# A change to a kernel

A Trainium2 kernel in Tile. Each change is traced through the code before it is run; then its result is given, and at the end why.

## The inputs

From the reference program:

~~~python
D_MODEL = 1024
BATCH = 1
SEQ = 512
DEPTH = 2
DEC_BATCH = 8
DEC_SEQ = 4
PAST_LEN = 4096
PAGE_SIZE = 128
N_MIXERS = 2
N_GDN = (DEPTH + 1) // 2
N_SSD = DEPTH // 2
CONV_W = 4
NORM_EPS = 1e-6
GDN_HEADS = 8
GDN_DK = 128
GDN_DV = 128
GDN_QK = GDN_HEADS * GDN_DK
GDN_VW = GDN_HEADS * GDN_DV
GDN_CONV_DIM = 2 * GDN_QK + GDN_VW
GDN_IN = GDN_CONV_DIM + GDN_VW + 2 * GDN_HEADS
GDN_CHUNK = 64
SSD_EXPAND = 2
SSD_DI = SSD_EXPAND * D_MODEL
SSD_HEADDIM = 64
SSD_HEADS = SSD_DI // SSD_HEADDIM
SSD_GROUPS = 4
SSD_DSTATE = 128
SSD_CONV_DIM = SSD_DI + 2 * SSD_GROUPS * SSD_DSTATE
SSD_IN = SSD_DI + SSD_CONV_DIM + SSD_HEADS
SSD_CHUNK = 64
D_FF = ((8 * D_MODEL + 3 * 256 - 1) // (3 * 256)) * 256
kernel_name = 'hybrid_gdn_ssd_decoder_step'
F32 = jnp.float32
_drawn_inputs = setup_inputs
def setup_inputs(seed: int = 0) -> dict:
    key = jax.random.key(seed)
    ks = iter(jax.random.split(key, 40))
    def nrm(shape, scale):
        return jax.random.normal(next(ks), shape, F32) * scale
    def dt_bias_init(shape):
        dt = jnp.exp(jax.random.uniform(next(ks), shape, F32, math.log(1e-3), math.log(0.1)))
        return dt + jnp.log(-jnp.expm1(-dt))
    def a_log_init(shape):
        return jnp.log(jax.random.uniform(next(ks), shape, F32, 1.0, 16.0))
    def gain(shape):
        return 1.0 + nrm(shape, 0.02)
    return {
        'x_prompt': nrm((BATCH, SEQ, D_MODEL), 1.0),
        'x_sample': nrm((DEC_BATCH, DEC_SEQ, D_MODEL), 1.0),
        'state_gdn_S': nrm((N_GDN, DEC_BATCH, GDN_HEADS, GDN_DK, GDN_DV), 0.05),
        'state_gdn_conv': nrm((N_GDN, DEC_BATCH, CONV_W - 1, GDN_CONV_DIM), 1.0),
        'state_ssd_h': nrm((N_SSD, DEC_BATCH, SSD_HEADS, SSD_HEADDIM, SSD_DSTATE), 0.1),
        'state_ssd_conv': nrm((N_SSD, DEC_BATCH, CONV_W - 1, SSD_CONV_DIM), 1.0),
        'mix_pre_norm': gain((DEPTH, D_MODEL)),
        'mix_post_norm': gain((DEPTH, D_MODEL)),
        'ffn_pre_norm': gain((DEPTH, D_MODEL)),
        'ffn_post_norm': gain((DEPTH, D_MODEL)),
        'gdn_w_in': nrm((N_GDN, D_MODEL, GDN_IN), D_MODEL ** -0.5),
        'gdn_conv_w': nrm((N_GDN, CONV_W, GDN_CONV_DIM), CONV_W ** -0.5),
        'gdn_A_log': a_log_init((N_GDN, GDN_HEADS)),
        'gdn_dt_bias': dt_bias_init((N_GDN, GDN_HEADS)),
        'gdn_norm_w': gain((N_GDN, GDN_DV)),
        'gdn_w_out': nrm((N_GDN, GDN_VW, D_MODEL), GDN_VW ** -0.5),
        'ssd_w_in': nrm((N_SSD, D_MODEL, SSD_IN), D_MODEL ** -0.5),
        'ssd_conv_w': nrm((N_SSD, CONV_W, SSD_CONV_DIM), CONV_W ** -0.5),
        'ssd_conv_b': nrm((N_SSD, SSD_CONV_DIM), 0.02),
        'ssd_dt_bias': dt_bias_init((N_SSD, SSD_HEADS)),
        'ssd_A_log': a_log_init((N_SSD, SSD_HEADS)),
        'ssd_D': 1.0 + nrm((N_SSD, SSD_HEADS), 0.1),
        'ssd_norm_w': gain((N_SSD, SSD_DI)),
        'ssd_w_out': nrm((N_SSD, SSD_DI, D_MODEL), SSD_DI ** -0.5),
        'ffn_w_gate': nrm((DEPTH, D_MODEL, D_FF), D_MODEL ** -0.5),
        'ffn_w_up': nrm((DEPTH, D_MODEL, D_FF), D_MODEL ** -0.5),
        'ffn_w_down': nrm((DEPTH, D_FF, D_MODEL), D_FF ** -0.5),
    }
def setup_inputs(seed=0):
    import zlib
    import numpy as np
    out = dict(_drawn_inputs(seed))
    spreads = {}
    factors = {}
    for name, (base, spread) in spreads.items():
        noise = np.random.default_rng([zlib.crc32(name.encode()), seed]).standard_normal(out[name].shape)
        drawn = base * np.exp(spread * noise) if base else spread * noise
        out[name] = __import__('jax').numpy.asarray(drawn.astype(out[name].dtype))
    for name, factor in factors.items():
        out[name] = (out[name] * factor).astype(out[name].dtype)
    return out
~~~

## The kernel

This version passes the check below. Parts that the changes do not touch are left out, as marked.

~~~python
from contextlib import ExitStack
import concourse.bass as bass
from concourse import mybir
F32 = mybir.dt.float32
F32R = mybir.dt.float32r
I32 = mybir.dt.int32
AF = mybir.ActivationFunctionType
ALU = mybir.AluOpType
PSUM = bass.MemoryType.PSUM
DRAM = bass.MemoryType.DRAM
P = 128
D = 1024
KD = D // P
SEQ = 512
NB = 8
TS = 4
T = SEQ + NB * TS
H2 = T // 2
TQ = H2 // 4
# ... lines 20 to 28 stand in the diff
SLEAD = 3
FINE = 12
WIDE = 4
NH0 = 4
# ... lines 33 to 38 stand in the diff
C_SQ = 752
# ... lines 40 to 74 left out
def _program(nc, tc, io, es):
    V, S, G, PE = nc.vector, nc.scalar, nc.gpsimd, nc.tensor
# ... lines 77 to 86 left out
    def dma(out, in_):
        nc.sync.dma_start(out=out, in_=in_)
# ... lines 89 to 92 left out
    class Flow:
# ... lines 94 to 96 left out
        def start(self, gen, delay=0.0):
            self.tasks.append([self.now + delay, None, gen])
# ... lines 99 to 125 left out
        def until(self, cond):
            while not cond():
                self.pump()
                if cond():
                    break
                at = [t[0] for t in self.tasks if t[1] is None and t[0] > self.now]
                assert at, "nothing left that the wait could end"
                self.now = min(at)
        def drain(self):
            while self.tasks:
                self.pump()
                at = [t[0] for t in self.tasks if t[1] is None and t[0] > self.now]
                if at:
                    self.now = min(at)
    flow = Flow()
    class State:
        pass
    st = State()
    st.x = [None, None]
    st.xh = [None, None]
    st.xl = [None, None]
# ... lines 147 to 153 stand in the diff
        for k in range(0, KD, n):
            dma(st.x[hf][:, k:k + n], io["xT"][:, k:k + n, half(hf)])
# ... lines 156 to 166 stand in the diff
    ones = cst[:, C_ONE:C_ONE + P]
    sel = cst[:, C_SEL:C_SEL + 1]
    sely = cst[:, C_SEL + 1:C_SEL + 2]
    I4 = cst[:, C_I4:C_I4 + 32]
    sel4 = cst[:, C_SEL + 3:C_SEL + 7]
    Ub = cst[0:32, C_UB:C_UB + 32]
    Ob = cst[0:32, C_OB:C_OB + 32]
    maskS = cst[0:32, C_MS:C_MS + 32]
    bm = cst[0:96, C_BM:C_BM + 8]
    def split(hi, lo, src):
        S.activation(out=hi, in_=src, func=AF.Copy)
        V.tensor_tensor(out=lo, in0=src, in1=hi.bitcast(F32), op=ALU.subtract)
    plan, ready = [], []
    def fetch_to(n):
        while len(ready) < min(n, len(plan)):
            src = plan[len(ready)]
            k, m = src.shape[1], src.shape[2]
            r = wraw.tile([P, k, m], F32, tag="w", name="wr")
            dma(r, src)
            if m < P:
                hl = wspl.tile([P, k, 2 * m], F32R, tag="h", name="whl")
                split(hl[:, :, 0:m], hl[:, :, m:2 * m], r)
                ready.append((hl, None))
                continue
            h = wspl.tile([P, k, m], F32R, tag="h", name="wh")
            lo = wspl.tile([P, k, m], F32R, tag="l", name="wl")
            split(h, lo, r)
            ready.append((h, lo))
# ... lines 195 to 201 left out
    def product(ps, w, ah, al, first=True, last=True, k0=0):
# ... lines 203 to 226 left out
    def units(seq, kept={}):
        out, held = [], None
        for srcs, *rest in seq:
            if id(srcs) in kept:
                out.append((srcs, *rest, len(plan), kept[id(srcs)]))
                held = None
                continue
            if held != id(srcs):
                base = len(plan)
                plan.extend(pieces(srcs))
                held = id(srcs)
            out.append((srcs, *rest, base, None))
# ... lines 239 to 244 stand in the diff
        ah, al = operand(hf)
        k0 = 0
        ws = pieces(srcs)
        for i, s in enumerate(ws):
            fetch_to(base + AHEAD + (i if kept is None else 0))
            if m < P:
                us = 0.15
                narrow(ps, base + i, ah, al)
            else:
                product(ps, ready[base + i] if kept is None else kept[i], ah, al, i == 0,
                        i == len(ws) - 1, k0)
# ... lines 256 to 262 stand in the diff
        h2, lo = (b, c) if first else (c, b)
        S.activation(out=a, in_=src, func=AF.Copy)
        S.activation(out=h2, in_=src, func=AF.Copy)
        V.tensor_tensor(out=lo, in0=src, in1=a.bitcast(F32), op=ALU.subtract)
    def scaled_split(hi, lo, src, w):
        S.activation(out=hi, in_=src, func=AF.Copy, scale=w)
        V.scalar_tensor_tensor(out=lo, in0=src, scalar=w, in1=hi.bitcast(F32),
                               op0=ALU.mult, op1=ALU.subtract)
    def rsqrt(src, eps):
        shape = [src.shape[0], src.shape[1]]
        x, h, y, t, u = (sqp.tile([P, 16], F32, tag="n" + n, name="n" + n)[0:shape[0], 0:shape[1]]
                      for n in "xhytu")
        V.tensor_scalar(out=x, in0=src, scalar1=eps, scalar2=None, op0=ALU.add)
        V.tensor_scalar(out=y.bitcast(I32), in0=x.bitcast(I32), scalar1=-0.5, scalar2=float(0x5F3759DF),
                        op0=ALU.mult, op1=ALU.add)
        V.tensor_scalar(out=h, in0=x, scalar1=-0.5, scalar2=None, op0=ALU.mult)
        V.tensor_tensor(out=t, in0=y, in1=y, op=ALU.mult)
        V.tensor_tensor(out=t, in0=t, in1=x, op=ALU.mult)
        V.tensor_scalar(out=u, in0=t, scalar1=0.375, scalar2=-1.25, op0=ALU.mult, op1=ALU.add)
        V.tensor_tensor(out=u, in0=u, in1=t, op=ALU.mult)
        V.scalar_tensor_tensor(out=y, in0=u, scalar=1.875, in1=y, op0=ALU.add, op1=ALU.mult)
        V.tensor_tensor(out=t, in0=y, in1=y, op=ALU.mult)
        V.tensor_tensor(out=t, in0=t, in1=h, op=ALU.mult)
        V.scalar_tensor_tensor(out=y, in0=t, scalar=1.5, in1=y, op0=ALU.add, op1=ALU.mult)
# ... lines 287 to 289 left out
        V.tensor_tensor(out=dg, in0=ident[0:TQ, 0:TQ].unsqueeze(1).to_broadcast([TQ, 4, TQ]),
                        in1=y.unsqueeze(2).to_broadcast([TQ, 4, TQ]), op=ALU.mult)
# ... lines 292 to 295 left out
        ps = bank("ms")[0:TQ, 0:4]
# ... lines 297 to 303 left out
    class Squares:
# ... lines 305 to 307 left out
        def square(self, src):
            if self.n == 0:
                S.activation(out=self.acc, in_=src, func=AF.Square)
            else:
                t = sqp.tile([P, H2], F32, tag="sq", name="sq", bufs=NSQ)
                S.activation(out=t, in_=src, func=AF.Square)
                self.add(self.lag - 1)
                self.late.append(t)
            self.n += 1
# ... lines 317 to 322 left out
    class Pre:
        def __init__(self, hf, kind, layer, free=False):
            self.hf, self.free, self.x = hf, free, st.x[hf]
            self.w = lambda k: nrm[:, kind, layer, k:k + 1]
            self.ss = Squares(2 if free else 1)
# ... lines 328 to 335 stand in the diff
                scaled_split(self.xh[:, k, :], self.xl[:, k, :], x, self.w(k))
            self.ss.square(x)
# ... lines 338 to 352 stand in the diff
                t = sqp.tile([P, H2], F32, tag="sq", name="xn", bufs=NSQ)
# ... lines 354 to 359 stand in the diff
    class Post:
        def __init__(self, kind, layer, fw, e=1e-6, extra=None):
            self.kind, self.layer, self.fw, self.e, self.extra = kind, layer, fw, e, extra
            self.ss = [None, None]
            st.ready = [False, False]
        def tile(self, m):
            def done(hf, ps):
                if self.ss[hf] is None:
                    self.ss[hf] = Squares()
                self.ss[hf].square(ps)
# ... lines 370 to 380 stand in the diff
            for k in range(KD):
                f = self.fw(k, hf)
                V.tensor_tensor(out=f, in0=f, in1=r, op=ALU.mult)
# ... lines 384 to 390 stand in the diff
        n = len(tiles)
        head = n - tail
        for srcs, done in tiles[:head]:
            seq += [(srcs, 0, operand, done), (srcs, 1, operand, done)]
        for hf in range(2):
# ... lines 396 to 408 stand in the diff
        dma(x, src)
        st.x[hf] = x
    def carve(t, n, h):
        return [t[:, i * 5 * h:(i + 1) * 5 * h].rearrange("p (c h) -> p c h", h=h) for i in range(n)]
    def softplus(scratch, y):
        e, z, q = scratch
        S.activation(out=e, in_=y, func=AF.Abs)
        S.activation(out=e, in_=e, func=AF.Exp, scale=-1.0)
        V.tensor_scalar(out=z, in0=e, scalar1=2.0, scalar2=None, op0=ALU.add)
        V.reciprocal(out=z, in_=z)
        V.tensor_tensor(out=z, in0=z, in1=e, op=ALU.mult)
        V.tensor_tensor(out=e, in0=z, in1=z, op=ALU.mult)
        V.tensor_scalar(out=q, in0=e, scalar1=1.0 / 17, scalar2=None, op0=ALU.mult)
        for n in (15, 13, 11, 9, 7, 5, 3):
            V.scalar_tensor_tensor(out=q, in0=q, scalar=1.0 / n, in1=e, op0=ALU.add, op1=ALU.mult)
        V.tensor_scalar(out=q, in0=q, scalar1=1.0, scalar2=2.0, op0=ALU.add, op1=ALU.mult)
        V.tensor_tensor(out=q, in0=q, in1=z, op=ALU.mult)
        V.scalar_tensor_tensor(out=q, in0=y, scalar=0.0, in1=q, op0=ALU.max, op1=ALU.add)
# ... lines 427 to 444 stand in the diff
            def f(hf, ps):
                if hf == 0:
                    R = self.rp.tile([P, RAWW], F32, tag="raw", name="raw")
# ... lines 448 to 469 stand in the diff
                    V.scalar_tensor_tensor(out=Ys, in0=rs[:, :, j:j + TS], scalar=w[:, j:j + 1],
                                           in1=Ys, op0=ALU.mult, op1=ALU.add)
                after(m, Y)
            return f
        def close(self, key):
            dma(io[key + "_cp"], self.cp)
            dma(io[key + "_cs"], self.cs)
# ... lines 477 to 497 left out
        st.updated = True
    def gdn():
# ... lines 500 to 508 left out
        conv = Conv(raws, "g", False)
        H = 8
        NP = H // 2
        mdram = dram.tile([NP, 32, 32, 32], F32, name="mdram")
        xd = [dram.tile([NP, 32, 32, 32], F32, name=f"xd{i}") for i in range(2)]
# ... lines 514 to 532 stand in the diff
        Gc = one.tile([P, 5, H], F32, name="Gc")
        neG = one.tile([P, 5, H], F32, name="neG")
        Gm = one.tile([P, 5, H], F32, name="Gm")
        hd = [State() for _ in range(H)]
        pr = [State() for _ in range(NP)]
        def rows(dst, src):
# ... lines 539 to 544 left out
            for c in range(NC):
# ... lines 546 to 552 stand in the diff
            for c in range(NC):
                PE.matmul(b[:, 16 * c:16 * c + 16], lhsT=ba[:, chunk(c)], rhs=I4[0:64, 0:16], start=True, stop=True)
            PE.matmul(b[0:32, 64:80], lhsT=ba[:, SEQ:T], rhs=I4[0:64, 0:16], start=True, stop=True)
# ... lines 556 to 558 left out
            V.tensor_tensor(out=y[:, :, 0:8], in0=cb[:, :, 8:16],
                            in1=gdt.unsqueeze(1).to_broadcast([P, 5, H]), op=ALU.add)
# ... lines 561 to 572 left out
            V.tensor_copy(out=Gc[:, 0:4, :], in_=b[:, 0:32].rearrange("p (c h) -> p c h", h=H))
# ... lines 574 to 580 stand in the diff
        def decay(p):
            for h in (2 * p, 2 * p + 1):
                d = hd[h]
                gr = t544("gr")
                dma(gr, gd[h].partition_broadcast(P))
                yield 0.0, 1.5
                d.E = tokt("E")
                d.Es = sm.tile([32, 32], F32, tag="Es", name="Es", bufs=6)
                for c in range(NC):
                    V.scalar_tensor_tensor(out=d.E[:, c, :], in0=gr[:, chunk(c)], scalar=Gm[:, c, h:h + 1],
                                           in1=maskP, op0=ALU.subtract, op1=ALU.min)
                V.scalar_tensor_tensor(out=d.Es, in0=gr[0:32, SEQ:T], scalar=Gm[0:32, 4, h:h + 1], in1=maskS,
                                       op0=ALU.subtract, op1=ALU.min)
                yield 0.0, 1.0
            for d in hd[2 * p:2 * p + 2]:
                S.activation(out=d.E, in_=d.E, func=AF.Exp)
                S.activation(out=d.Es, in_=d.Es, func=AF.Exp)
                d.decay = True
        def k_after(m, Y):
# ... lines 600 to 603 left out
            S.activation(out=d.k, in_=Y, func=AF.Silu)
            if e == 0:
                pr[p].ssk = sm.tile([P, 2, 5], F32, tag="ssk", name="ssk")
                G.memset(pr[p].ssk, 1.0)
# ... lines 608 to 614 stand in the diff
            kt = dbank("ktok")
# ... lines 616 to 648 left out
            V.tensor_reduce(out=cf[0:32, 4:5], in_=d.Es.rearrange("p (b t) -> p t b", t=TS)[:, TS - 1, :],
# ... lines 650 to 653 left out
            d.kps = late.tile([96, P], F32R, tag="kps", name="kps3")
# ... lines 655 to 661 stand in the diff
            X = sm.tile([n, 16, 16], F32, tag="X", name="X", bufs=1)
# ... lines 663 to 703 left out
            for s in range(2):
# ... lines 705 to 711 stand in the diff
            Y = tokt("Y").rearrange("p (e t) (c i) -> p e t c i", t=2, i=32)
            for t in range(2):
                for e in range(2):
                    for b in range(4):
                        dma(Y[32 * b:32 * b + 32, e, t],
                            xd[t][p, 16 * e + b:16 * e + 16:4].rearrange("c j i -> j c i"))
# ... lines 718 to 776 left out
        def q_after(m, Y):
# ... lines 778 to 780 left out
            S.activation(out=d.q, in_=Y, func=AF.Silu)
            d.gr = t544("eg")
            dma(d.gr, egd[h].partition_broadcast(P))
# ... lines 784 to 790 stand in the diff
            q, r2 = d.q, pr[p].rk2[:, e, :]
# ... lines 792 to 810 left out
            V.tensor_copy(out=pr[p].qs2[64 * e:64 * e + 64], in_=ps[64 * e:64 * e + 64, 0:H2])
# ... lines 812 to 816 left out
        def v_after(m, Y):
# ... lines 818 to 824 stand in the diff
            yield lambda: hasattr(pr[p], "irk")
            irk = pr[p].irk[:, e, :]
            vt = dbank("vtok")
            for c in range(NC):
                PE.transpose(vt[:, chunk(c)], v[:, chunk(c)], ident)
            vs = dbank("vsm")
            PE.transpose(vs[0:32, 0:P], v[:, SEQ:T], ident)
            d.v = tokt("vs")
            V.tensor_tensor(out=d.v, in0=vt.rearrange("p (c k) -> p c k", k=P),
                            in1=irk[:, 0:NC].unsqueeze(2).to_broadcast([P, NC, P]), op=ALU.mult)
            d.vs = sm.tile([32, P], F32, tag="vs", name="vs", bufs=3)
            V.tensor_scalar(out=d.vs, in0=vs[0:32, 0:P], scalar1=irk[0:32, 4:5], scalar2=None,
                            op0=ALU.mult)
            yield 0.6, 1.2
            yield lambda: hasattr(pr[p], "Dt") and hasattr(d, "qe")
            yield lambda: live[0] < LIVE
            live[0] += 1
            d.o = d.q
            d.left = 2
            flow.start(scan(h))
            flow.start(sample(h))
        live = [0, 0]
        def ended(h):
            d = hd[h]
            d.left -= 1
            if d.left == 0:
                live[0] -= 1
# ... lines 852 to 858 stand in the diff
            o = d.o
            St = None
            for c in range(NC):
# ... lines 862 to 864 left out
                else:
                    PE.matmul(ps[:, 0:P], lhsT=d.k[:, chunk(c)], rhs=St, start=True, stop=True)
# ... lines 867 to 877 stand in the diff
                    V.tensor_copy(out=Sn, in_=ps[:, 2 * P:3 * P])
# ... lines 879 to 916 left out
            r = sm.tile([64, P], F32, tag="rs", name="rs", bufs=1)
# ... lines 918 to 933 left out
        def o_norm(p):
# ... lines 935 to 962 left out
            for e, d in enumerate(ds):
# ... lines 964 to 968 left out
                else:
                    for hf in range(2):
                        rb = spread(y.rearrange("p (j g) -> p g j", g=4)[:, 2 * e + hf])
                        o = d.o[:, half(hf)]
                        V.scalar_tensor_tensor(out=o, in0=o, scalar=nw, in1=rb, op0=ALU.mult, op1=ALU.mult)
# ... lines 974 to 976 left out
                d.done = True
# ... lines 978 to 983 stand in the diff
            return f
        tile_of = {"q": lambda h: ([io["g_w"][h]], conv.done(h, q_after)),
# ... lines 986 to 1006 stand in the diff
# ... lines 1007 to 1009 left out
        for hf in range(2):
            oh[hf] = act.tile([P, KD, H2], F32R, tag="x", name="oh")
            ol[hf] = act.tile([P, KD, H2], F32R, tag="x", name="ol")
            for h in range(8):
                split(oh[hf][:, h, :], ol[hf][:, h, :], og[h // 4][:, h % 4, half(hf)])
        for hf in range(2):
            reload_x(hf, from_dram[hf])
        fw = [t544("fw") for _ in range(KD)]
        post = Post(1, 0, lambda m, hf: fw[m][:, half(hf)])
        post.pre = lambda hf: Pre(hf, 2, 0, True)
        op = lambda hf: ((lambda k: oh[hf][:, k, :]), (lambda k: ol[hf][:, k, :]))
        tiles = [([io["g_wo"][m]], post.tile(m)) for m in range(8)]
        wx = ExitStack()
# ... lines 1023 to 1029 stand in the diff
                if todo:
                    i, s = todo.pop(0)
                    kept[i].append(keep(wk, s))
        ox.push(wx)
        return ox, lx, [(d.kps, d.w3, d.el[:, 4:12], io["g_S0"][h], io["g_Ss"][h], j)
                        for h, d in enumerate(hd) for j in range(2)], kept
    def start_first(tiles, operand, lead):
        seq = []
        for hf in range(2):
            for srcs, done in tiles[:lead]:
                seq.append((srcs if hf == 0 else list(srcs), hf, operand, done))
        for srcs, done in tiles[lead:]:
            seq += [(srcs, 0, operand, done), (srcs, 1, operand, done)]
        return seq
    def ffn(layer, last, before, lx, items, kept=None):
# ... lines 1045 to 1051 left out
        def gate_done(m):
            def f(hf, ps):
                t = ev.tile([P, H2], F32, tag="sg", name="sg", bufs=3)
                V.tensor_tensor(out=t, in0=ps, in1=st.r[hf], op=ALU.mult)
                S.activation(out=t, in_=t, func=AF.Silu)
                sg[m, hf] = t
                V.tensor_tensor(out=t, in0=t, in1=st.r[hf], op=ALU.mult)
            return f
        def up_done(m):
            def f(hf, ps):
                t = sg.pop((m, hf))
# ... lines 1063 to 1078 stand in the diff
            first = [[(srcs, hf, xop, done) for srcs, done in tiles[:KEPT]] for hf in range(2)]
            rest = [(srcs, hf, xop, done) for srcs, done in tiles[KEPT:] for hf in range(2)]
            n = 2 * (2 * NL - KEPT)
            us = units(first[0] + rest[:n] + first[1] + rest[n:],
# ... lines 1083 to 1090 stand in the diff
                g2 = pool(f"f{layer}_g2", 1, fx)
                for i in range(2):
                    for j in range(2):
                        gt[i][j].append(g2.tile([P, KFF - NL, H2], F32R, name=f"gb{i}{j}"))
                st.updated = False
                flow.start(updates(pool(f"f{layer}_u", 1, fx), items), 10.0)
# ... lines 1097 to 1099 left out
        class Next(Pre if not last else State):
            def square(self, k):
                if not last:
                    return super().square(k)
                dma(io["yT"][:, k, half(self.hf)], st.x[self.hf][:, k, :])
            def end(self):
                if not last:
                    yield from super().end()
                    dma(xdram[self.hf], st.x[self.hf])
# ... lines 1109 to 1115 stand in the diff
        post.pre = pre
        op = lambda hf: ((lambda k: gated(hf, k)[0]), (lambda k: gated(hf, k)[1]))
        tiles = []
# ... lines 1119 to 1125 stand in the diff
        lx.close()
    def ssd():
# ... lines 1128 to 1137 left out
        sm = pool("s_sm", 2, cx)
# ... lines 1139 to 1144 stand in the diff
        ys = [act.tile([P, 4, T], F32, tag="x", name="ys") for _ in range(2)]
        ys += [one.tile([P, 4, T], F32, name=f"ys{i}") for i in range(2)]
        nw = one.tile([P, 16], F32, name="s_nw")
        dma(nw, io["s_nw"])
# ... lines 1149 to 1161 left out
        def rows(dst, src):
# ... lines 1163 to 1170 left out
            dma(dst[:, SEQ:T], at[0:32, P:P + 32])
        def dt_done(hf, ps):
# ... lines 1173 to 1179 stand in the diff
            for c in range(NC):
                PE.matmul(b[:, 32 * c:32 * c + 32], lhsT=dtT[:, chunk(c)], rhs=I4[0:64], start=True, stop=True)
            PE.matmul(b[0:32, P:P + 32], lhsT=dtT[:, SEQ:T], rhs=I4[0:64], start=True, stop=True)
# ... lines 1183 to 1239 left out
        def c_task(gi):
            g = gp[gi]
            h0 = []
            def load(n):
                for b in range(len(h0), min(n, NB)):
                    h0.append(big.tile([P, 512], F32, tag="h0T", name="h0T", bufs=NH0))
                    dma(h0[b], io["s_h0T"][b, :, 512 * gi:512 * gi + 512])
# ... lines 1247 to 1286 left out
        def w_task(m):
# ... lines 1288 to 1314 left out
                yield 0.0, 0.9
# ... lines 1316 to 1322 stand in the diff
            y = ys[gi][:, mj, :]
            xp = dbank("xtok")
            for c in range(NC):
                PE.transpose(xp[:, chunk(c)], xf[:, chunk(c)], ident)
            ps = dbank("xsm")
            PE.transpose(ps[0:32, 0:P], xf[:, SEQ:T], ident)
# ... lines 1329 to 1377 left out
            V.scalar_tensor_tensor(out=y[:, 0:SEQ], in0=xf[:, 0:SEQ], scalar=Dc[:, m:m + 1], in1=yd,
                                   op0=ALU.mult, op1=ALU.add)
            V.scalar_tensor_tensor(out=y[:, SEQ:T], in0=xf[:, SEQ:T], scalar=Dc[:, m:m + 1],
                                   in1=yo[:, 384:416], op0=ALU.mult, op1=ALU.add)
# ... lines 1382 to 1388 stand in the diff
            G.tensor_copy(out=d.last, in_=ep[:, SEQ + TS - 1:T:TS])
            d.done = True
        sz = {}
        def z_done(m):
# ... lines 1393 to 1401 stand in the diff
            t = sz.pop(m)
            yield lambda: hasattr(pr[m], "y")
            y = pr[m].y
            V.tensor_tensor(out=y, in0=y, in1=t, op=ALU.mult)
            if not hasattr(st, "first"):
                st.first = True
                S.activation(out=yacc, in_=y, func=AF.Square)
                return
            S.activation(out=t, in_=y, func=AF.Square)
            yield 0.0, 1.0
            V.tensor_tensor(out=yacc, in0=yacc, in1=t, op=ALU.add)
        W = io["s_w"]
        tiles = [([io["s_wdt"]], dt_done)]
# ... lines 1415 to 1430 left out
        for i, u in enumerate(units(start_first(tiles, xop, SLEAD))):
            flow.until(lambda: st.ready[u[1]])
            m = xs.get(id(u[0]))
            if m is not None and u[1] == 0:
                if m > 1:
                    flow.until(lambda: hasattr(pr[m - 2], "done"))
                if m == 0:
# ... lines 1438 to 1444 stand in the diff
        cx.close()
        yp = pool("s_y", 4, sx)
        yh, yl = {}, {}
        for hf in range(2):
            for j in range(2):
                if hf == 0:
                    a = act.tile([P, KD, H2], F32R, tag="x", name="yh")
# ... lines 1452 to 1456 left out
                for k in range(8):
                    m = 8 * j + k
                    src = ys[m // 4][:, m % 4, half(hf)]
                    scaled_split(a[:, k, :], b[:, k, :], src, nw[:, m:m + 1])
        for hf in range(2):
            reload_x(hf, from_dram[hf])
        fw = [t544("fw") for _ in range(KD)]
        post = Post(1, 1, lambda m, hf: fw[m][:, half(hf)], 1e-12, yacc)
# ... lines 1465 to 1471 stand in the diff
    ffn(0, False, *gdn())
    ffn(1, True, *ssd())
    flow.drain()
def host_inputs(inputs):
# ... lines 1476 to 1483 left out
    def tiles(w, m=P):
# ... lines 1485 to 1488 left out
    def hist(v):
# ... lines 1490 to 1515 left out
    out["f_g"] = np.stack([tiles(a) for a in f("ffn_w_gate")])
    out["f_u"] = np.stack([tiles(a) for a in f("ffn_w_up")])
# ... lines 1518 to 1548 left out
    io = {n: nc.dram_tensor(n + "_in", a.shape, F32, kind="ExternalInput").ap() for n, a in arrays.items()}
    for n, s in OUTS.items():
        io[n] = nc.dram_tensor(n + "_out", s, F32, kind="ExternalOutput").ap()
# ... lines 1552 to 1555 left out
~~~

## The check

Each version is built for the chip and then run in the instruction-level simulator with its race detector on. The run must end, and the outputs must be finite and agree with the reference within bounds. A version can fail by a data race, a semaphore race, a deadlock, NaN or inf, wrong values, a read of memory that it has not written, or a refusal by the build. The simulator fills memory that was never written with NaN and refuses most reads of bytes that still belong to an earlier tile. Tile gives a tile its slot at its first write; tiles of one tag take their slots in the order in which the code first writes them, while other ready work may be reordered; a deadlock over slots is found when the kernel is built.

## Change 1, to the kernel above

~~~diff
--- before.py
+++ after.py
@@ -20,9 +20,9 @@
 NC = SEQ // P
 KFF = 22
 NSQ = 6
-AHEAD = 5
-NL = 4
-KEPT = 6
+AHEAD = 4
+NL = 5
+KEPT = 4
 HELD = 3
 NZ = 2
 ZLAG = 3
@@ -33,6 +33,35 @@
 PACE = 5.0
 LIVE = 3
 RAWW = 3 + SEQ + NB * 7
+ORDER = ("k0 k1 z0 q0 q1 z1 k2 k3 v0 v1 z2 q2 q3 k4 k5 v2 v3 q4 q5 k6 k7 v4 v5 q6 q7 v6 v7 "
+         "z3 z4 z5 z6 z7")
+GLEAD = 3
+FREE_G = (True, False)
+FREE_S = (False, False)
+NEWTON = 2.5
+TILE = 1.0
+FACTOR = 5.0
+D_FIN = 2.5
+D_DEC0 = 8.0
+D_DEC1 = 3.5
+D_DEC = 3.5
+D_KT = 3.5
+D_QT = 11.0
+D_VT = 2.5
+D_ON = 3.0
+D_XT = 6.0
+D_WT = 16.0
+D_GT = 2.0
+D_INV = 1.0
+D_MG = 3.0
+D_S1 = 0.8
+D_S2 = 1.2
+D_X3 = 3.0
+D_BT = 1.5
+D_B0 = 0.0
+T_G = 5
+T_F = 4
+T_S = 4
 BIG = 1.0e30
 C_ID, C_U, C_MP, C_ONE, C_UB, C_OB, C_MS = 0, 128, 256, 384, 512, 544, 576
 C_OQ, C_QQ, C_I4, C_SM, C_BM, C_SEL = 608, 640, 672, 704, 736, 744
@@ -147,7 +176,8 @@
     st.r = [None, None]
     st.ready = [False, False]
     st.turn = 0
-    st.held = {}
+    st.free = [False, False]
+    st.held = [[], []]
     def half(i):
         return slice(i * H2, (i + 1) * H2)
     def load_x(hf, n):
@@ -156,11 +186,9 @@
     for hf in range(2):
         st.x[hf] = act.tile([P, KD, H2], F32, tag="x", name="x")
     cst = const.tile([P, C_N], F32, name="cst")
-    dma(cst, io["cst"])
     nrm = const.tile([P, 4, 2, KD], F32, name="nrm")
     dma(nrm, io["nrm"])
     load_x(0, 2)
-    load_x(1, 2)
     ident = cst[:, C_ID:C_ID + P]
     Umat = cst[:, C_U:C_U + P]
     maskP = cst[:, C_MP:C_MP + P]
@@ -239,6 +267,8 @@
         return out
     def emit(u, fine=False, wide=False):
         srcs, hf, operand, done, base, kept = u
+        if len(st.held[0] + st.held[1]) >= (HELD if wide else 2):
+            flow.until(lambda: st.r[hf] is not None)
         m = srcs[0].shape[2]
         us = 0.342
         ps = mmt(wide)
@@ -256,7 +286,10 @@
             k0 += s.shape[1]
             if fine and i < len(ws) - 1:
                 flow.product(us * s.shape[1])
-        done(hf, ps)
+        if st.free[hf] and st.r[hf] is None:
+            st.held[hf].append((done, ps))
+        else:
+            done(hf, ps)
         flow.product(us * (s.shape[1] if fine else k0))
     def stack(tile, src, first):
         a, b, c = (tile[32 * i:32 * i + 32] for i in range(3))
@@ -328,8 +361,7 @@
             self.xh = act.tile([P, KD, H2], F32R, tag="x", name="xh")
             self.xl = act.tile([P, KD, H2], F32R, tag="x", name="xl")
             st.xh[hf], st.xl[hf] = self.xh, self.xl
-            if free:
-                st.r[hf] = None
+            st.r[hf], st.free[hf] = None, free
         def square(self, k):
             x = self.x[:, k, :]
             if self.free:
@@ -338,15 +370,16 @@
         def end(self):
             if self.free:
                 st.ready[self.hf] = True
-                yield 0.0, 4.0
+                yield 0.0, FACTOR
             y = rsq(self.ss.sum(), 1e-6)
-            yield 0.0, 1.0
+            yield 0.0, NEWTON
             r = spread(y)
             st.ready[self.hf] = True
             if self.free:
                 st.r[self.hf] = sqp.tile([P, H2], F32, tag="sq", name="r", bufs=NSQ)
                 S.activation(out=st.r[self.hf], in_=r, func=AF.Copy)
-                for done, ps in st.held.pop(self.hf, []):
+                while st.held[self.hf]:
+                    done, ps = st.held[self.hf].pop(0)
                     done(self.hf, ps)
                 return
             for k in range(KD):
@@ -354,6 +387,11 @@
                 V.scalar_tensor_tensor(out=t, in0=self.x[:, k, :], scalar=self.w(k),
                                        in1=r, op0=ALU.mult, op1=ALU.mult)
                 split(self.xh[:, k, :], self.xl[:, k, :], t)
+    def scaled(out, ps, hf):
+        if st.free[hf]:
+            V.tensor_tensor(out=out, in0=ps, in1=st.r[hf][0:ps.shape[0]], op=ALU.mult)
+        else:
+            V.tensor_copy(out=out, in_=ps)
     def xop(hf):
         xh, xl = st.xh[hf], st.xl[hf]
         return (lambda k: xh[:, k, :]), (lambda k: xl[:, k, :])
@@ -370,11 +408,11 @@
                 S.activation(out=self.fw(m, hf), in_=ps, func=AF.Copy,
                              scale=nrm[:, self.kind, self.layer, m:m + 1])
                 if self.ss[hf].n == KD:
-                    flow.start(self.finish(hf), 1.0)
+                    flow.start(self.finish(hf), D_FIN)
             return done
         def finish(self, hf):
             y = rsq(self.ss[hf].sum(), self.e, None if self.extra is None else self.extra[:, half(hf)])
-            yield 0.0, 1.0
+            yield 0.0, NEWTON
             r = spread(y)
             x = st.x[hf]
             pre = self.pre(hf)
@@ -384,7 +422,7 @@
                 E = G if k % 3 == 2 else V
                 E.tensor_tensor(out=x[:, k, :], in0=x[:, k, :], in1=f, op=ALU.add)
                 pre.square(k)
-                yield 0.0, 0.6
+                yield 0.0, TILE
             yield from pre.end()
     def ab(tiles, operand, tail):
         seq = []
@@ -396,13 +434,6 @@
             for srcs, done in tiles[head:]:
                 seq.append((srcs if hf == 0 else list(srcs), hf, operand, done))
         return seq
-    pres = [Pre(hf, 0, 0) for hf in range(2)]
-    for pre in pres:
-        for k in range(KD):
-            pre.square(k)
-    for pre in pres:
-        flow.start(pre.end())
-    flow.drain()
     from_dram = [io["xT"][:, :, half(0)], io["xT"][:, :, half(1)]]
     def reload_x(hf, src):
         x = act.tile([P, KD, H2], F32, tag="x", name="x")
@@ -427,18 +458,20 @@
         return q
     class Conv:
         def __init__(self, rp, key, bias):
-            self.rp = rp
+            self.rp, self.key = rp, key
             self.w = const.tile([P, 24, 4], F32, tag="cw" + key, name="cw")
-            dma(self.w, io[key + "_cw"])
             self.b = None
             if bias:
                 self.b = const.tile([P, 24], F32, tag="cb" + key, name="cb")
-                dma(self.b, io[key + "_cb"])
             self.hist = self.rp.tile([P, 24, NB, 3], F32, tag="hist", name="hist", bufs=1)
-            dma(self.hist, io[key + "_hist"])
             self.cp = self.rp.tile([P, 24, 3], F32, tag="cp", name="cp", bufs=1)
             self.cs = self.hist
             self.raw, self.Y = {}, {}
+        def load(self):
+            dma(self.w, io[self.key + "_cw"])
+            if self.b is not None:
+                dma(self.b, io[self.key + "_cb"])
+            dma(self.hist, io[self.key + "_hist"])
         def done(self, m, after):
             w = self.w[:, m]
             bias = 0.0 if self.b is None else self.b[:, m:m + 1]
@@ -448,22 +481,34 @@
                     self.raw[m] = R
                     Y = self.rp.tile([P, T], F32, tag="conv", name="conv")
                     self.Y[m] = Y
-                    S.activation(out=Y[:, half(0)], in_=ps, func=AF.Identity, scale=w[:, 3:4], bias=bias)
                     G.memset(R[:, 0:3], 0.0)
                     rs = R[:, 515:RAWW].rearrange("p (b t) -> p b t", t=7)
                     G.tensor_copy(out=rs[:, :, 0:3], in_=self.hist[:, m])
-                    S.activation(out=R[:, 3:3 + H2], in_=ps, func=AF.Copy)
+                    if st.free[0]:
+                        scaled(R[:, 3:3 + H2], ps, 0)
+                        ps = R[:, 3:3 + H2]
+                    S.activation(out=Y[:, half(0)], in_=ps, func=AF.Identity, scale=w[:, 3:4], bias=bias)
+                    if not st.free[0]:
+                        S.activation(out=R[:, 3:3 + H2], in_=ps, func=AF.Copy)
                     return
                 R = self.raw.pop(m)
                 rs = R[:, 515:RAWW].rearrange("p (b t) -> p b t", t=7)
-                S.activation(out=R[:, 3 + H2:515], in_=ps[:, 0:SEQ - H2], func=AF.Copy)
-                S.activation(out=rs[:, :, 3:7],
-                             in_=ps[:, SEQ - H2:H2].rearrange("p (b t) -> p b t", t=TS), func=AF.Copy)
+                Y = self.Y.pop(m)
+                Ys = Y[:, SEQ:T].rearrange("p (b t) -> p b t", t=TS)
+                sampled = ps[:, SEQ - H2:H2].rearrange("p (b t) -> p b t", t=TS)
+                if st.free[1]:
+                    r = st.r[1]
+                    V.tensor_tensor(out=R[:, 3 + H2:515], in0=ps[:, 0:SEQ - H2], in1=r[:, 0:SEQ - H2], op=ALU.mult)
+                    V.tensor_tensor(out=rs[:, :, 3:7], in0=sampled,
+                                    in1=r[:, SEQ - H2:H2].rearrange("p (b t) -> p b t", t=TS), op=ALU.mult)
+                    S.activation(out=Y[:, H2:SEQ], in_=R[:, 3 + H2:515], func=AF.Identity, scale=w[:, 3:4], bias=bias)
+                    S.activation(out=Ys, in_=rs[:, :, 3:7], func=AF.Identity, scale=w[:, 3:4], bias=bias)
+                else:
+                    S.activation(out=R[:, 3 + H2:515], in_=ps[:, 0:SEQ - H2], func=AF.Copy)
+                    S.activation(out=rs[:, :, 3:7], in_=sampled, func=AF.Copy)
+                    S.activation(out=Y[:, half(1)], in_=ps, func=AF.Identity, scale=w[:, 3:4], bias=bias)
                 G.tensor_copy(out=self.cp[:, m], in_=R[:, 512:515])
                 G.tensor_copy(out=self.cs[:, m], in_=rs[:, :, 4:7])
-                Y = self.Y.pop(m)
-                S.activation(out=Y[:, half(1)], in_=ps, func=AF.Identity, scale=w[:, 3:4], bias=bias)
-                Ys = Y[:, SEQ:T].rearrange("p (b t) -> p b t", t=TS)
                 for j in range(3):
                     V.scalar_tensor_tensor(out=Y[:, 0:SEQ], in0=R[:, j:j + SEQ], scalar=w[:, j:j + 1],
                                            in1=Y[:, 0:SEQ], op0=ALU.mult, op1=ALU.add)
@@ -514,19 +559,22 @@
         gd = dram.tile([H, T], F32, name="gd")
         egd = dram.tile([H, T], F32, name="egd")
         rd = dram.tile([H, T], F32, name="rd")
-        og = [act.tile([P, 4, T], F32, tag="x", name="og") for _ in range(2)]
+        og = []
         nw = one.tile([P, 1], F32, name="g_nw")
-        dma(nw, io["g_nw"])
         gA = one.tile([P, H], F32, name="g_A")
         gdt = one.tile([P, H], F32, name="g_dt")
-        dma(gA, io["g_A"].partition_broadcast(P))
-        dma(gdt, io["g_dt"].partition_broadcast(P))
         kqm = one.tile([P, NB, 32], F32, name="kqm")
         G.memset(kqm, 0.0)
-        for x in xd:
-            for r in (0, 16):
-                dma(x[:, :, r:r + 16, 16 - r:32 - r].rearrange("p n j i -> (p n) j i"),
-                    kqm.rearrange("p b (c i) -> p (b c) i", i=16))
+        def load_small():
+            conv.load()
+            dma(gA, io["g_A"].partition_broadcast(P))
+            dma(gdt, io["g_dt"].partition_broadcast(P))
+            dma(nw, io["g_nw"])
+        def load_zeros():
+            for x in xd:
+                for r in (0, 16):
+                    dma(x[:, :, r:r + 16, 16 - r:32 - r].rearrange("p n j i -> (p n) j i"),
+                        kqm.rearrange("p b (c i) -> p (b c) i", i=16))
         cb = one.tile([P, 5, 16], F32, name="cb")
         G.memset(cb, 0.0)
         ba = t544("ba")[0:64]
@@ -546,7 +594,7 @@
                 dma(dst[:, chunk(c)], gt[8 * c:8 * c + 8, 0:P])
             dma(dst[:, SEQ:T], gt[0:8, P:P + 32])
         def ba_done(hf, ps):
-            V.tensor_copy(out=ba[:, half(hf)], in_=ps[0:64])
+            scaled(ba[:, half(hf)], ps[0:64], hf)
             if hf == 0:
                 return
             b = bank()
@@ -574,7 +622,7 @@
             V.tensor_copy(out=Gc[0:32, 4, :], in_=b[0:32, 32:40])
             V.tensor_tensor(out=Gm, in0=Gc, in1=sp[:, :, 8:16], op=ALU.add)
             rows(gd, Gc)
-            flow.start(decay(0), 8.0)
+            flow.start(decay(0), D_DEC0)
             S.activation(out=neG, in_=Gc, func=AF.Exp)
             rows(egd, neG)
             V.tensor_scalar(out=neG, in0=neG, scalar1=-1.0, scalar2=None, op0=ALU.mult)
@@ -608,7 +656,7 @@
                 pr[p].rk2 = sm.tile([P, 2, 5], F32, tag="rk2", name="rk2")
                 pr[p].Us = sm.tile([64, 32], F32, tag="Us", name="Us")
                 pr[p].inv = 0
-            flow.start(k_task(h), 4.5)
+            flow.start(k_task(h), D_KT)
         def k_task(h):
             p, e = divmod(h, 2)
             d = hd[h]
@@ -655,7 +703,7 @@
             stack(d.kps, kps, True)
             pr[p].inv += 1
             if pr[p].inv == 2:
-                flow.start(invert(p), 1.0)
+                flow.start(invert(p), D_INV)
         def invert(p):
             n = 64
             U = sm.tile([n, 16, 16], F32, tag="U", name="U", bufs=1)
@@ -705,7 +753,7 @@
                 r = slice(16 * s, 16 * s + 16)
                 dma(xd[0][p][:, r, r], X[32 * s:32 * s + 32])
                 dma(xd[1][p][:, r, r], XT[32 * s:32 * s + 32])
-            flow.start(merge(p), 2.0)
+            flow.start(merge(p), D_MG)
         def merge(p):
             Dt = tok.tile([P, 2, NC, P], F32, tag="Dt", name="Dt", bufs=2)
             G.memset(Dt, 0.0)
@@ -784,7 +832,7 @@
             d.el = late.tile([P, 12], F32, tag="el", name="el")
             G.tensor_copy(out=d.el[:, 0:4], in_=d.gr[:, P - 1:SEQ:P])
             G.tensor_copy(out=d.el[:, 4:12], in_=d.gr[:, SEQ + TS - 1:T:TS])
-            flow.start(q_task(h), 6.5)
+            flow.start(q_task(h), D_QT)
         def q_task(h):
             d = hd[h]
             p, e = divmod(h, 2)
@@ -818,7 +866,7 @@
             h = m - 16
             v = t544("vT")
             S.activation(out=v, in_=Y, func=AF.Silu)
-            flow.start(v_task(h, v), 3.5)
+            flow.start(v_task(h, v), D_VT)
         def v_task(h, v):
             d = hd[h]
             p, e = divmod(h, 2)
@@ -852,7 +900,7 @@
                 p = h // 2
                 d.ended = True
                 if hasattr(hd[h ^ 1], "ended"):
-                    flow.start(o_norm(p), 4.0)
+                    flow.start(o_norm(p), D_ON)
         def scan(h):
             d = hd[h]
             p, e = divmod(h, 2)
@@ -867,11 +915,11 @@
                     r = sm.tile([P, P], F32, tag="r", name="r", bufs=3)
                     V.scalar_tensor_tensor(out=r, in0=ps[:, 0:P], scalar=neG[:, c, h:h + 1],
                                            in1=d.v[:, c, :], op0=ALU.mult, op1=ALU.add)
-                    yield 0.25, 0.8
+                    yield 0.25, D_S1
                 PE.matmul(ps[:, P:2 * P], lhsT=pr[p].Dt[:, e, c, :], rhs=r, start=True, stop=True)
                 w = sm.tile([P, P], F32, tag="w", name="w", bufs=3)
                 S.activation(out=w, in_=ps[:, P:2 * P], func=AF.Copy)
-                yield 0.25, 0.8
+                yield 0.25, D_S2
                 PE.matmul(ps[:, 2 * P:3 * P], lhsT=d.kp[:, c, :], rhs=w, start=True, stop=True)
                 Sn = sm.tile([P, P], F32, tag="S", name="S", bufs=4)
                 if c == 0:
@@ -978,6 +1026,9 @@
         def z_done(h):
             def f(hf, ps):
                 z = og[h // 4][:, h % 4, :]
+                if st.free[hf]:
+                    scaled(z[:, half(hf)], ps, hf)
+                    ps = z[:, half(hf)]
                 S.activation(out=z[:, half(hf)], in_=ps, func=AF.Silu)
                 if hf:
                     hd[h].z = z
@@ -986,21 +1037,41 @@
                    "k": lambda h: ([io["g_w"][8 + h]], conv.done(8 + h, k_after)),
                    "v": lambda h: ([io["g_w"][16 + h]], conv.done(16 + h, v_after)),
                    "z": lambda h: ([io["g_w"][24 + h]], z_done(h))}
-        order = ("k0 k1 q0 q1 k2 k3 v0 v1 q2 q3 k4 k5 v2 v3 q4 q5 k6 k7 v4 v5 q6 q7 v6 v7 "
-                 "z0 z1 z2 z3 z4 z5 z6 z7").split()
+        order = ORDER.split()
         tiles = [([io["g_ba"]], ba_done)]
         names = {}
         for n in order:
             tiles.append(tile_of[n[0]](int(n[1])))
             names[id(tiles[-1][0])] = n
-        for u in units(start_first(tiles, xop, 1)):
+        us = units(start_first(tiles, xop, GLEAD))
+        fetch_to(1)
+        dma(cst, io["cst"])
+        load_x(1, 2)
+        fetch_to(3)
+        def first(hf):
+            pre = Pre(hf, 0, 0, FREE_G[hf])
+            for k in range(KD):
+                pre.square(k)
+                yield 0.0, 0.0 if hf == 0 else D_BT
+            yield from pre.end()
+        flow.start(first(0))
+        flow.start(first(1), D_B0)
+        for i, u in enumerate(us):
+            flow.until(lambda: st.ready[u[1]])
             n = names.get(id(u[0]))
-            if n is not None and u[1] == 0 and n[0] == "k":
+            if i == GLEAD:
+                load_small()
+            if i == 2 * GLEAD - 1:
+                if GLEAD > 2:
+                    flow.start(decay(1), D_DEC1)
+                load_zeros()
+                og += [act.tile([P, 4, T], F32, tag="x", name="og") for _ in range(2)]
+            if n is not None and u[1] == 0 and i >= GLEAD and n[0] == "k":
                 h = int(n[1])
                 if h >= 4:
                     flow.until(lambda: hasattr(hd[h - 4], "ended"))
                 if h % 2 == 1 and h < 7:
-                    flow.start(decay(h // 2 + 1), 5.0)
+                    flow.start(decay(h // 2 + 1), D_DEC)
             emit(u)
         flow.drain()
         conv.close("g")
@@ -1023,7 +1094,7 @@
         wk = pool("g_wk", KEPT * 2, wx)
         kept = [[] for _ in range(KEPT)]
         todo = [(i, s) for i in range(KEPT) for s in pieces([io["f_u" if i % 2 else "f_g"][0, i // 2]])]
-        us = units(ab(tiles, op, tail=4))
+        us = units(ab(tiles, op, tail=T_G))
         for n, u in enumerate(us):
             emit(u, True, True)
             for _ in range(2 - n % 2):
@@ -1063,16 +1134,9 @@
                 V.tensor_tensor(out=t, in0=t, in1=ps, op=ALU.mult)
                 split(*gated(hf, m), t)
             return f
-        def held(done):
-            def f(hf, ps):
-                if st.r[hf] is None:
-                    st.held.setdefault(hf, []).append((done, ps))
-                else:
-                    done(hf, ps)
-            return f
         tiles = []
         for m in range(KFF):
-            tiles += [([io["f_g"][layer, m]], held(gate_done(m))), ([io["f_u"][layer, m]], held(up_done(m)))]
+            tiles += [([io["f_g"][layer, m]], gate_done(m)), ([io["f_u"][layer, m]], up_done(m))]
         if kept is None:
             us = units(start_first(tiles, xop, 2 * NL))
         else:
@@ -1083,8 +1147,6 @@
                        {id(tiles[i][0]): kept[i] for i in range(KEPT)})
         for i, u in enumerate(us):
             flow.until(lambda: st.ready[u[1]])
-            if len(st.held.get(u[1], [])) >= HELD:
-                flow.until(lambda: st.r[u[1]] is not None)
             if before is not None and (u[1] if kept is None else i == 4 * NL):
                 before.close()
                 before = None
@@ -1109,7 +1171,7 @@
                     from_dram[self.hf] = xdram[self.hf]
         def pre(hf):
             if not last:
-                return Next(hf, 0, layer + 1)
+                return Next(hf, 0, layer + 1, FREE_S[hf])
             n = Next()
             n.hf = hf
             return n
@@ -1119,7 +1181,7 @@
         for m in range(8):
             w = io["f_d"][layer, m]
             tiles.append(([w], post.tile(m)))
-        for u in units(ab(tiles, op, tail=3)):
+        for u in units(ab(tiles, op, tail=T_F)):
             emit(u, True, True)
         flow.until(lambda: st.updated)
         fx.close()
@@ -1139,6 +1201,7 @@
         cone = pool("s_cone", 1, cx)
         tokt = lambda n: tok.tile([P, NC, P], F32, tag="k", name=n)
         conv = Conv(raws, "s", True)
+        conv.load()
         H = 32
         ad = dram.tile([H, T], F32, name="ad")
         ead = dram.tile([H, T], F32, name="ead")
@@ -1173,7 +1236,7 @@
             if hf == 0:
                 dt_done.t = t544("dtT")[0:64]
             dtT = dt_done.t
-            V.tensor_copy(out=dtT[:, half(hf)], in_=ps[0:64])
+            scaled(dtT[:, half(hf)], ps[0:64], hf)
             if hf == 0:
                 return
             b = bank()
@@ -1316,7 +1379,7 @@
         def x_after(m, Y):
             xf = t544("xf")
             S.activation(out=xf, in_=Y, func=AF.Silu)
-            flow.start(x_task(m, xf), 6.0)
+            flow.start(x_task(m, xf), D_XT)
         def x_task(m, xf):
             gi, mj = divmod(m, 4)
             d, g = pr[m], gp[gi]
@@ -1382,7 +1445,7 @@
             t1 = t544("t1")
             V.tensor_tensor(out=t1[:, P:SEQ], in0=yo[:, 0:3 * P], in1=ep[:, P:SEQ], op=ALU.mult)
             V.tensor_tensor(out=t1[:, SEQ:T], in0=g.yo[:, mj, :], in1=ep[:, SEQ:T], op=ALU.mult)
-            yield 2.0, 1.5
+            yield 2.0, D_X3
             V.tensor_tensor(out=y[:, P:T], in0=y[:, P:T], in1=t1[:, P:T], op=ALU.add)
             d.y = y
             d.last = late.tile([P, NB], F32, tag="last", name="last", bufs=16)
@@ -1393,9 +1456,13 @@
             def f(hf, ps):
                 if hf == 0:
                     sz[m] = t544("sz")
-                S.activation(out=sz[m][:, half(hf)], in_=ps, func=AF.Silu)
+                t = sz[m][:, half(hf)]
+                if st.free[hf]:
+                    scaled(t, ps, hf)
+                    ps = t
+                S.activation(out=t, in_=ps, func=AF.Silu)
                 if hf:
-                    flow.start(gate(m), 2.0)
+                    flow.start(gate(m), D_GT)
             return f
         def gate(m):
             gi, mj = divmod(m, 4)
@@ -1438,7 +1505,7 @@
                     flow.until(lambda: hasattr(dt_done, "ok"))
                     flow.start(w_task(0))
                 if m % 2 == 0 and m < 14:
-                    flow.start(w_task(m + 2), 16.0)
+                    flow.start(w_task(m + 2), D_WT)
             emit(u, i < FINE, i < WIDE)
         flow.drain()
         conv.close("s")
@@ -1465,7 +1532,7 @@
         post.pre = lambda hf: Pre(hf, 2, 1, True)
         op = lambda hf: ((lambda k: yh[hf, k // 8][:, k % 8, :]), (lambda k: yl[hf, k // 8][:, k % 8, :]))
         tiles = [([io["s_wo"][m]], post.tile(m)) for m in range(8)]
-        for u in units(ab(tiles, op, tail=3)):
+        for u in units(ab(tiles, op, tail=T_S)):
             emit(u, True, True)
         return sx, lx, [(pr[4 * g + m].xw3, gp[g].B3, pr[4 * g + m].last, io["s_h0"][4 * g + m],
                          io["s_hs"][4 * g + m], j) for g in range(4) for j in range(2) for m in range(4)]
~~~

### Trace

1. Hunks in order.
 - Constants: AHEAD 5→4, NL 4→5, KEPT 6→4; ORDER, GLEAD=3, FREE_G=(True, False), FREE_S and many delays are added.
 - State: `st.free` is new, and `st.held` becomes two lists.
 - `dma(cst, ...)` and `load_x(1, 2)` leave the preamble.
 - `emit`: a wait on held units and a generic hold of `(done, ps)` (PSUM banks of `mmt`).
 - `Pre`: sets `st.r` and `st.free` for every kind; `end` pops `st.held[hf]`.
 - `scaled`: a new helper, PSUM times `st.r[hf]`.
 - Post, `ab`, the old `pres` loop: delays change; the loop is removed.
 - `Conv`: DMAs of `w`, `b`, `hist` move to `load()`; `done` gains scaled branches.
 - `gdn`: `load_small`, `load_zeros`, late `og` (tag "x"), `first(hf)`, a new unit loop.
 - ffn and ssd: `held` wrapper dropped, `Next` gets FREE_S, `conv.load()` comes right after the constructor, `scaled` in `dt_done` and `z_done`.

2. cst. Who writes it before the first read? `dma(cst, io["cst"])` now stands in `gdn` after `fetch_to(1)`. `fetch_to` reads only `wraw` and `wspl` tiles, and the views `ident`, `ones` read nothing when made. The norm tasks that use `ones` or `ident` start later at `flow.start(first(0))`. Lines 500 to 508 are left out. On the printed lines cst is written first.

3. Half 1 input. `load_x(1, 2)` precedes `flow.start(first(1), D_B0)`, whose `pre.square(k)` is the first reader of `st.x[1]`. Ordered by data dependence, which Tile tracks.

4. The wait in `emit`. `flow.until(lambda: st.r[hf] is not None)` counts held units of both halves but waits on the current half. Could a unit of half 1, which is not free, wait for an `st.r[1]` that never comes? With GLEAD=3, `start_first` gives i=0: ba half 0; i=1: k0 half 0; i=2: k1 half 0; i=3,4,5: the same three for half 1; then z0 half 0, z0 half 1, and so on. i=0 leaves held[0]=[ba]. i=1 sees length 1 and leaves [ba, k0]. i=2 sees length 2, and emit is not wide, so it waits for `st.r[0]`. The task `first(0)` yields FACTOR then NEWTON and sets it, popping the whole list in the same step. At i=3 the list is empty, so half 1 never waits. No deadlock there.

5. ffn holds. Both halves are free there: each wait is on its own half, or on an `st.r[0]` already set, so two half-1 units may be held while half-0 units complete directly. For w_out, `ab` puts half-1 units last, and `Pre(0, 2, 0, True)` is made only after half 0's eighth `done`. Then `st.free[1]` is False, so those units call `done` at once. Consistent.

6. What does the flush of step 4 run? At i=2 the pop calls `ba_done(0, ps)` and then the conv closure of k0 for half 0. `scaled(ba[:, half(0)], ps[0:64], 0)` is a VectorE multiply with one PSUM input and `st.r[0][0:64]` in SBUF, both starting at partition 0. Legal, since the Trainium skill's PSUM page allows a VectorE instruction one PSUM tensor input.

7. The k0 closure at hf=0. With `w = self.w[:, m]` taken at m=8, it runs `G.tensor_copy(out=rs[:, :, 0:3], in_=self.hist[:, m])`, the scaled write of `R[:, 3:3 + H2]` (columns 3 to 275), and `S.activation(out=Y[:, half(0)], in_=ps, func=AF.Identity, scale=w[:, 3:4], bias=bias)`. So it reads `self.hist[:, 8]` and `self.w[:, 8, 3]`. Who wrote them?
 - The constructor formerly did, with `dma(self.w, ...)` and `dma(self.hist, ...)`; both lines are removed from it.
 - The writes are now in `load()`, called by `load_small()`.
 - `load_small()` runs under `if i == GLEAD:`, that is at i=3, before the emit of unit 3.

 The k0 closure has run during the emit of i=2.

8. Could something delay that closure to i=3? At i=2 either the list has two entries, and the wait forces the flush, or `st.r[0]` was set earlier and k0's closure ran directly at i=1. Both come before i=3. After the wait, k1's own closure (m=9) also runs inside i=2, since `st.r[0]` is set. So two closures read the conv weights and history ahead of their only DMA. `start_first` holds exactly these three units before index 3, and the order string begins "k0 k1".

9. Could Tile put the DMA first anyway? Dependencies follow the traced order: the `tensor_copy` and the `activation` are traced first, and the later DMA into `self.w` or `self.hist` becomes a write after those reads. Nothing turns it into a producer. `self.hist` (tag "hist", bufs=1) and `self.w` (tag "cwg") have no other printed writer before then; `self.cs` aliases hist but is written only in half 1's closure. In layer 0 no earlier user fills the tags in printed code. The reads therefore meet memory without contents of that tile: certain on every schedule.

10. The other moved loads. `gA` and `gdt` are needed after the `if hf == 0: return` of `ba_done`, reached with half 1 at i=3, after `load_small()` in that trip. `nw` is needed in `o_norm`, much later. `load_zeros` runs at i=5, ahead of any printed write of `xd` by `invert`, whose start hangs on two `k_task`s after half 1 of k0 and k1; k0's half 1 is i=4, k1's i=5, after the load in that same trip. `og` is filled at i=5 and z0 comes at i=6. These close; only the conv loads come too late.

11. `st.r[0]` lives in a "sq" slot through the whole gdn projection, leaving five of NSQ=6 for `xn` and squares. Slots come from a free pool, and the `xn` tiles each release after their `split`, so no cycle shows. ssd: `conv.load()` follows the constructor and FREE_S is False twice, so `scaled` becomes the former copy. Sizes for NL=5 cannot be formed, since the pools are left out.

12. Weighing. The early reads of `self.hist` and `self.w` in steps 7 and 8 are met within the first three units and do not depend on timing. The remaining hunks closed or gave no definite fault. The forecast is that the version stops on a read of conv weights or history never written; an uncertainty is whether the builder itself objects first, as the tile has no slot until its later first write.

Verdict before the run: it reads memory that it has not written, or goes out of bounds (chance of passing: 4 in 100).

### Result

The version read memory that it had not written, or went out of bounds.

~~~text
RuntimeError: Attempt to read data for sbuf tensor hist_107 (id: 11) accessed memory that's uninitialized
~~~

## Trying a fix

Steps 7 and 8 found this fault: `hist_107` in the message is the tile behind `self.hist`, read by k0's closure (m=8) during the emit of i=2, while `load_small()` waits for i=3. A repair has to place the `hist` and `w` loads before that flush; i=1 precedes it, and a direct k0 closure too.

~~~diff
--- before.py
+++ after.py
@@ -1060,5 +1060,5 @@
             flow.until(lambda: st.ready[u[1]])
             n = names.get(id(u[0]))
-            if i == GLEAD:
+            if i == 1:
                 load_small()
             if i == 2 * GLEAD - 1:
~~~

At i=0 only `ba_done` can run or be held, and its half 0 needs no loaded constant. The loads are then traced before k0's unit is emitted, so every closure finds `hist` and the weights written. Bytes and slots stay the same; only four or five DMAs move up the sync queue. What remains is a hidden second fault: the left-out pools may not fit NL=5, or held PSUM tiles and the longer-lived `r` may meet a slot limit. Chance of passing: 85 in 100.

The patched version passed the check.

The run confirms that `load_small()` at unit 1 cures the fault; the patched version was not run on a chip. It adds no hand-written wait. It gives up only the later place of the loads, which now stand ahead of any weight fetches that the emits of units 1 and 2 issue. The forecast's "four or five DMAs" is exactly five: `w`, `hist`, `gA`, `gdt`, `nw`. `ssd` loads right after its constructor, so no other printed place needs mending.

## Why change 1 failed

A tile's first write has to be traced before its first read, and a deferred closure reads when it is run, not when it is made. The rule comes from the order of the code and from dependencies that follow it. Before the change, the constructor's DMAs protected these lines. By inference a chip would give wrong results too: the copy would take whatever bytes lie in the tile's slot; this was not run on a chip.

The trace in hindsight. The forecast was right, and steps 7 and 8 decided it. Step 9 rested on dependencies that follow traced order, which the result bears out. The doubt in step 12, that the builder might object first, is settled: the error was raised on an attempt to read data. The trace also named `self.w` as read too early; the message does not show that read, and the patched version loads both tiles at unit 1. Space for `NL = 5`, which step 11 left open, and the slot of `st.r[0]`, for which it saw no cycle, held in the patched version.

To carry over. When a load moves from a constructor into a step of a loop, find the first read of the tile, including reads in deferred callbacks flushed by a wait, and check that the load is traced before that read; it may stand in the same trip, ahead of the call that runs the callback.
